# A change to a kernel

A Trainium2 kernel in Tile. Each change is traced through the code before it is run; then its result is given, and at the end why.

## The inputs

From the reference program:

~~~python
D_MODEL = 1024
BATCH = 1
SEQ = 512
DEPTH = 1
DEC_BATCH = 8
DEC_SEQ = 8
PAST_LEN = 1024
PAGE_SIZE = 128
N_DA_HEADS = 4
DA_DK = 64
DA_DV = 128
DA_WIDTH = N_DA_HEADS * DA_DV
QK_WIDTH = N_DA_HEADS * 2 * DA_DK
N_SG_GROUPS = 4
SG_CH = (D_MODEL - DA_WIDTH) // N_SG_GROUPS
SG_WIDTH = N_SG_GROUPS * SG_CH
CHUNK = 128
IN_WIDTH = 2 * QK_WIDTH + DA_WIDTH + 2 * SG_WIDTH
MIX_WIDTH = DA_WIDTH + SG_WIDTH
N_BUCKETS = 32
MAX_DISTANCE = 128
Q_BLOCK = 128
N_EXPERT_GROUPS = 4
EXPERTS_PER_GROUP = 4
N_EXPERTS = N_EXPERT_GROUPS * EXPERTS_PER_GROUP
TOP_K_IN_GROUP = 2
D_EXPERT = 512
N_MOD = 6
EPS = 1e-6
kernel_name = "hymba_diffattn_gmlp_hmoe_step"
_first_inputs = setup_inputs
_narrow_inputs = setup_inputs
~~~

The reference program's inputs, by name, type and shape:

~~~text
x_prompt: float32 [1, 512, 1024]
x_sample: float32 [8, 8, 1024]
c_prompt: float32 [1, 1024]
c_sample: float32 [8, 1024]
cache_k: float32 [80, 1, 128, 4, 128]
cache_v: float32 [80, 1, 128, 4, 128]
page_table: int32 [8, 8]
w_ada: float32 [1, 1024, 6144]
b_ada: float32 [1, 6144]
w_in: float32 [1, 1024, 2560]
w_o: float32 [1, 1024, 1024]
lam_q1: float32 [1, 64]
lam_k1: float32 [1, 64]
lam_q2: float32 [1, 64]
lam_k2: float32 [1, 64]
g_subln: float32 [1, 128]
rel_bias: float32 [32, 4]
g_sg_ln: float32 [1, 4, 128]
b_sg_ln: float32 [1, 4, 128]
w_s: float32 [1, 4, 128, 128]
b_s: float32 [1, 4, 128]
w_rg: float32 [1, 1024, 4]
b_rg: float32 [1, 4]
w_re: float32 [1, 1024, 16]
b_re: float32 [1, 16]
w_gate: float32 [1, 16, 1024, 512]
w_up: float32 [1, 16, 1024, 512]
w_down: float32 [1, 16, 512, 1024]
g_final: float32 [1024]
~~~

## The kernel

This version passes the check below. Parts that the changes do not touch are left out, as marked.

~~~python
import math
from contextlib import ExitStack
import numpy as np
import concourse.bass as bass
import concourse.tile as tile
from concourse import mybir
from concourse._compat import with_exitstack
F32 = mybir.dt.float32
F32R = mybir.dt.float32r
I32 = mybir.dt.int32
AF = mybir.ActivationFunctionType
ALU = mybir.AluOpType
AX = mybir.AxisListType
PSUM = bass.MemoryType.PSUM
DRAM = bass.MemoryType.DRAM
D = 1024
NTOK = 576
EPS = 1e-6
LAM_INIT = 0.8 - 0.6 * math.exp(-0.3 * 0)
NEG = -1e30
WLEN = 1160
W0P = 776
NBIG = 4
NSMALL = 9
NSTAT = 2 * NBIG + NSMALL
NOVER = 24
NJOB = NSTAT + NOVER
AHEAD = 10
HURRY = 4
MAX_EXACT = 16
def _bucket(n):
    n = np.maximum(n, 0)
    nf = np.maximum(n, 1).astype(np.float32)
    large = MAX_EXACT + (np.log(nf / np.float32(MAX_EXACT)) / np.float32(np.log(128 / MAX_EXACT))
                         * np.float32(32 - MAX_EXACT)).astype(np.int32)
    large = np.minimum(large, 31)
    return np.where(n < MAX_EXACT, n, large)
class _Cols:
    def __init__(self):
        self.parts = []
        self.at = {}
        self.n = 0
    def add(self, name, a):
        a = np.asarray(a, np.float32)
        full = np.zeros((128, a.shape[1]), np.float32)
        full[:a.shape[0]] = a
        self.at[name] = (self.n, self.n + a.shape[1], a.shape[0])
        self.parts.append(full)
        self.n += a.shape[1]
def _constants():
# ... lines 51 to 74 left out
    c.add("iota_r", np.tile(i, (128, 1)))
    c.add("iota_j", np.tile(np.arange(NOVER), (128, 1)))
# ... lines 77 to 80 left out
    c.add("iota_e", np.tile(np.arange(16), (128, 1)))
    c.add("rev_e", np.tile(15 - np.arange(16), (128, 1)))
    c.add("pri", np.tile(4 - np.arange(4), (128, 1)))
# ... lines 84 to 94 left out
    d.add("rep", np.tile(np.eye(8), (1, 8)))
# ... lines 96 to 104 left out
_AT, _AT_START, _CONST, _START = _constants()
@with_exitstack
def step_kernel(ctx, tc, a, dbg=None):
# ... lines 108 to 112 left out
    V, A, G, S = nc.vector, nc.scalar, nc.gpsimd, nc.sync
    keep = tc.keep_in_program_order
    def pool(name, bufs=1, stack=ctx, **kw):
        return stack.enter_context(tc.tile_pool(name=name, bufs=bufs, **kw))
# ... lines 117 to 120 left out
    def ring(p, n, tag):
        return lambda name, dt=F32: p.tile([128, n], dt, tag=tag, name=name)
    page = ring(pool("rc", 5), 1024, "c")
# ... lines 124 to 130 left out
    vslot = ring(pool("rv", 5, first), 2048, "v")
    def tiny(shape, name, dt=F32, bufs=4):
        return small_tiles.tile(shape, dt, name=name, bufs=bufs)
    kinds = {}
    def open_banks(**n):
        banks.close()
        kinds.clear()
        for kind, bufs in n.items():
            kinds[kind] = pool("p" + kind, bufs, banks, space=PSUM, reuse_waits="tile")
    def bank(kind, name="bank"):
        kind = kind if kind in kinds else "w"
        return kinds[kind].tile([128, 512], F32, tag=kind, name=name)
    open_banks(acc=4, w=4)
    def rows_of(row, n, parts=128):
        return bass.AP(tensor=row.tensor, offset=row.offset, ap=[[0, parts], [1, n]])
    blob = con.tile([128, _CONST.shape[1]], F32, name="blob")
    startt = vslot("startt")
    def C(name):
        table, at = (startt, _AT_START) if name in _AT_START else (blob, _AT)
        lo, hi, rows = at[name]
        return table[:rows, lo:hi]
    clock, loaded, done, pinned = 0.0, 0.0, {}, False
    def on_pe(op, out, a, *rest, **kw):
        nonlocal clock
        rows, n = out.shape[0], math.prod(out.shape[1:])
        clock += max(n, 32) / 2400 * (1 if a.dtype == F32R else 4 * min(rows, 128) / 128 if rows in (32, 64) else 4 if op is
                                      nc.tensor.matmul else 2)
        ins = op(out, a, *rest, **kw)
        if pinned:
            keep(ins)
    class T:
        matmul = staticmethod(lambda *a, **kw: on_pe(nc.tensor.matmul, *a, **kw))
        transpose = staticmethod(lambda *a, **kw: on_pe(nc.tensor.transpose, *a, **kw))
    def arrival(us):
        nonlocal loaded
        loaded = max(loaded, clock) + us
        return loaded + 2.0
    def in_turn(*streams):
        nonlocal clock
        live = [[g, 0.0] for g in streams]
        while live:
# ... lines 172 to 177 left out
            try:
                wait = next(live[n][0])
                live[n][1] = clock + wait if isinstance(wait, (int, float)) else wait
            except StopIteration:
                del live[n]
# ... lines 183 to 197 left out
    mhalf = con.tile([128, 8], F32, name="mhalf")
    G.memset(mhalf, -0.5)
    def rsqrt(src, parts, n, scale):
        t = tiny([128, 8], "rsq")
        V.tensor_scalar(t[:parts, :n], src, scale, EPS, op0=ALU.mult, op1=ALU.add)
        r = tiny([128, 8], "rsr")
        G.tensor_tensor(r[:parts, :n], t[:parts, :n], mhalf[:parts, :n], op=ALU.pow)
        return r[:parts, :n]
    def split(raw, h, l):
        A.copy(h, raw)
        V.tensor_tensor(l, raw, h, op=ALU.subtract)
# ... lines 209 to 211 left out
    cT = ph.tile([128, 8, 32], F32, name="cT")
# ... lines 213 to 215 left out
    V.tensor_scalar(ce, ce, 1.0, None, op0=ALU.add)
# ... lines 217 to 219 left out
    def ada_rows(banks_, tile_of):
        for k0 in (0, 4):
            ws = [tile_of(k) for k in range(k0, k0 + 4)]
            for cc, pm in enumerate(banks_):
                for g in range(4):
                    T.matmul(pm[32 * g:32 * g + 32, :], cT[:, k0 + g, :], ws[g][:, cc * 512:(cc + 1) * 512],
                             start=(k0 == 0), stop=(k0 > 0))
    modd = dram.tile([4, 65, 1024], F32, name="modd")
# ... lines 228 to 237 left out
        for cc in range(2):
# ... lines 239 to 245 left out
        for cc in range(2):
# ... lines 247 to 254 left out
    MOD = {"g1": 0, "sh2": 1, "sc2": 2, "g2": 3}
    def load_mod(m, nm, sample):
        S.dma_start(m, modd[MOD[nm], :64, :] if sample else rows_of(modd[MOD[nm], 64:65, :], 1024))
        return m
# ... lines 259 to 264 left out
        for k2 in range(2):
# ... lines 266 to 280 left out
    shT = ph.tile([128, 8, 9], F32, name="shT")
    scT = ph.tile([128, 8, 9], F32, name="scT")
    hs = ph.tile([128, 8, 128], F32R, name="hs")
# ... lines 284 to 319 left out
    def mm3(out, x, w, first, last):
        T.matmul(out, x[0], w[0], start=first, stop=False)
        T.matmul(out, x[0], w[1], start=False, stop=False)
        T.matmul(out, x[1], w[0], start=False, stop=last)
    def mm2(out, x, w, first, last):
        T.matmul(out, x, w[0], start=first, stop=False)
        T.matmul(out, x, w[1], start=False, stop=last)
    qTs = ph.tile([128, 4, 64], F32, name="qTs")
    kTs = ph.tile([128, 4, 64], F32, name="kTs")
    vsm = [x.tile([64, 512], F32, name="vsm") for x in (pd, ph)]
    mgs = mid.tile([64, 1024], F32, name="mgs")
    modT = mid.tile([128, 3, 8], F32, name="modT")
    def load_win(c, k2):
        raw = wpage("win")
        S.dma_start(raw.rearrange("p (k f) -> p k f", k=2),
                    w_in[0, k2 * 256:(k2 + 1) * 256, c * 512:(c + 1) * 512].rearrange("(k p) f -> p k f", p=128))
        return raw
    def z_steps(c, done, sample, load, ahead=None):
        acc = [bank("acc") for _ in range(4)]
        sb = bank("x")
        ws = {}
        def prepare(k2):
            if k2 < 4:
                raw = load(c, k2)
                wh, wl = wpage("winh", F32R), wpage("winl", F32R)
                split(raw, wh, wl)
                ws[k2] = [[x[:, k * 512:(k + 1) * 512] for x in (wh, wl)] for k in range(2)]
        prepare(0)
        for k2 in range(4):
# ... lines 349 to 372 left out
        pz, pzs = bank("acc"), bank("acc")
# ... lines 374 to 386 left out
    def key_rows(h, kT):
        pk = bank("w")
        for t in range(4):
            T.transpose(pk[:, t * 128:(t + 1) * 128], kT[:, t * 128:(t + 1) * 128], ident)
        kn = half("kn")
        V.tensor_copy(kn, pk)
        S.dma_start(nk_prompt[0, 0, :, h, :].rearrange("(t p) d -> p t d", p=128),
                    kn.rearrange("p (t d) -> p t d", t=4))
    def attention_tables():
# ... lines 396 to 403 left out
        V.tensor_scalar(lam, lam, LAM_INIT, None, op0=ALU.add)
# ... lines 405 to 409 left out
        bw = dram.tile([4, WLEN], F32, name="bw")
# ... lines 411 to 419 left out
        S.dma_start(hank, bass.AP(tensor=bwt.tensor, offset=bwt.offset + W0P, ap=[[1, 128], [WLEN, 4], [1, 256]]))
# ... lines 421 to 427 left out
        for j in range(2):
            pf = bank("w")
            T.matmul(pf, C("flip"), hank[:, 2 * j:2 * j + 2, :], start=True, stop=True)
            V.tensor_copy(biasP[:, 2 * j:2 * j + 2, :], pf.rearrange("p (h c) -> p h c", h=2))
        S.dma_start(far, rows_of(rel_bias[31:32, :], 4))
        hdv = hd.rearrange("r (p j) -> r j p", j=8)
        for j in range(2):
            pf = bank("w")
            T.matmul(pf, C("seld"), hdv[:, 4 * j:4 * j + 4, :], start=True, stop=True)
            V.tensor_copy(biasD[:, j * 512:(j + 1) * 512], pf)
        V.memset(snew, NEG)
        pf = bank("w")
        T.matmul(pf[:, :8], C("seld"), hdn, start=True, stop=True)
        for b in range(8):
            V.tensor_copy(snew[:, b, 8 * b:8 * b + 8], pf[:, :8])
        S.dma_start(gsub, rows_of(g_subln, 128))
        V.tensor_scalar(gsub, gsub, 1.0 - LAM_INIT, None, op0=ALU.mult)
    lam = ph.tile([128, 1], F32, name="lam")
    nlam = ph.tile([128, 1], F32, name="nlam")
    cfac = pd.tile([128, 1], F32, name="cfac")
    biasP = ph.tile([128, 4, 256], F32, name="biasP")
    far = ph.tile([128, 4], F32, name="far")
    biasD = pd.tile([128, 1024], F32, name="biasD")
    snew = pd.tile([128, 8, 64], F32, name="snew")
    junk = mid.tile([128, 128], F32, name="junk")
    gsub = mid.tile([128, 128], F32, name="gsub")
    kvi = pd.tile([128, 8, 4], I32, name="kvi")
    def page_rows():
        pti = tiny([128, 8], "pti", I32, bufs=1)
        for i in range(8):
            pg_ = page_table[:, i:i + 1]
            S.dma_start(pti[16 * i:16 * i + 16], bass.AP(tensor=pg_.tensor, offset=pg_.offset, ap=[[0, 16], [8, 8]]))
        ptf = tiny([128, 8], "ptf", bufs=1)
        V.tensor_copy(ptf, pti)
        keep(V.scalar_tensor_tensor(kvi, ptf[:, :, None].to_broadcast([128, 8, 4]), 64.0,
                                    C("pid16")[:, None, :].to_broadcast([128, 8, 4]), op0=ALU.mult, op1=ALU.add))
    def gather(t, view, idx):
        G.indirect_dma_start(out=t, out_offset=None, in_=view,
                             in_offset=bass.IndirectOffsetOnAxis(ap=idx, axis=0))
        return t
    ck = cache_k.rearrange("n l (r h j) a d -> (n l r h) (j a d)", r=16, h=4)
    cv = cache_v.rearrange("n l (r h j) a d -> (n l r h) (j a d)", r=16, h=4)
    oacc = mgs[:, :512]
    qbd = pd.tile([128, 8, 4, 32], F32, name="qbd")
    mxn = pd.tile([128, 8], F32, name="mxn")
    def decode_start():
# ... lines 474 to 478 left out
        for b in range(8):
            for h in range(4):
                T.matmul(pn[32 * h:32 * h + 32, b * 64:(b + 1) * 64], qbd[:, b, h, :], kTs[:, h, :],
                         start=True, stop=True)
        V.tensor_tensor(snew, pn.rearrange("p (b k) -> p b k", b=8), snew, op=ALU.add)
        V.reduce_max(mxn, snew, axis=AX.X)
# ... lines 485 to 491 left out
    def decode_all():
        kr, vr = ([[None] * 4 for _ in range(8)] for _ in range(2))
        def fetch(t, slot, view, b, ns):
            if b < 8:
                for n in ns:
                    t[b][n] = gather(slot("kvraw"), view, kvi[:, b, n:n + 1])
                    done["kv", b, n, view is cv] = arrival(1.46)
        def scores(b, hf, P):
            yield ("kv", b, 2 * hf + 1, False)
            sp = bank("s")
            for pair in range(2):
                kts = []
                for h in (2 * pair, 2 * pair + 1):
                    pk = bank("w")
                    for j in range(4):
                        T.transpose(pk[:, j * 128:(j + 1) * 128],
                                    kr[b][2 * hf + j // 2][:, (j % 2) * 512 + h * 128:(j % 2) * 512 + (h + 1) * 128], ident)
                    kts.append(half("ktr"))
                    (V.tensor_copy if h % 2 else A.copy)(kts[-1], pk)
                yield 1.1
                for h in (2 * pair, 2 * pair + 1):
                    T.matmul(sp[32 * h:32 * h + 32, :], qbd[:, b, h, :], kts[h % 2], start=True, stop=True)
                yield 0.0
            V.tensor_tensor(P[:, hf * 512:(hf + 1) * 512], sp, biasD[:, hf * 512:(hf + 1) * 512], op=ALU.add)
            fetch(kr, kslot, ck, b + 1, (2 * hf, 2 * hf + 1))
            if hf == 0:
                fetch(vr, vslot, cv, b + 1, (0, 1))
        def softmax(b, P):
            Pn = tiny([128, 64], "Pn", bufs=2)
            mx = tiny([128, 1], "mxd")
            V.reduce_max(mx, P, axis=AX.X)
            V.tensor_scalar(mx, mx, mxn[:, b:b + 1], -1.0, op0=ALU.max, op1=ALU.mult)
            sm = tiny([128, 2], "smd")
            A.activation(P, P, AF.Exp, bias=mx, accum_out=sm[:, 0:1])
            A.activation(Pn, snew[:, b, :], AF.Exp, bias=mx, accum_out=sm[:, 1:2])
            st = tiny([128, 1], "std")
            V.tensor_tensor(st, sm[:, 0:1], sm[:, 1:2], op=ALU.add)
            V.reciprocal(st, st)
            cb = tiny([128, 32], "cbd", bufs=2)
            V.tensor_scalar(cb, C("cmask"), st, cfac, op0=ALU.mult, op1=ALU.mult)
            done["P", b] = clock + 5.5
            return P, Pn, cb
        def values(b, P, Pn, cb):
            yield ("P", b)
            pa = bank("s")
            for j in range(8):
                T.matmul(pa[:, j * 32:(j + 1) * 32], P[:, j * 128:(j + 1) * 128], cb, start=True, stop=True)
            T.matmul(pa[:64, 256:288], Pn, cb, start=True, stop=True)
            aT = half("aTd")
            A.copy(aT[:, :256], pa[:, :256])
            V.tensor_copy(aT[:64, 256:288], pa[:64, 256:288])
            yield 0.9
            yield ("kv", b, 3, True)
            po = bank("s")
            for j in range(8):
                g = j % 4
                T.matmul(po[32 * g:32 * g + 32, :], aT[:, j * 32:(j + 1) * 32],
                         vr[b][j // 2][:, (j % 2) * 512:(j % 2 + 1) * 512], start=(j < 4), stop=(j >= 4 and g > 0))
            T.matmul(po[0:32, :], aT[:64, 256:288], vsm[0], start=False, stop=True)
            om = half("omd")
            V.tensor_tensor(om.rearrange("p (h d) -> p h d", h=4), po.rearrange("p (h d) -> p h d", h=4),
                            C("hmask")[:, :, None].to_broadcast([128, 4, 128]), op=ALU.mult)
            fetch(vr, vslot, cv, b + 1, (2, 3))
            yield 1.2
            pq = bank("s")
            T.matmul(pq[:64, :], C("selo")[:, 56 - 8 * b:120 - 8 * b], om, start=True, stop=True)
            if b == 0:
                V.tensor_copy(oacc, pq[:64, :])
            else:
                V.tensor_tensor(oacc, pq[:64, :], oacc, op=ALU.add)
        fetch(kr, kslot, ck, 0, range(4))
        fetch(vr, vslot, cv, 0, range(4))
        before = None
        for b in range(8):
            P = page("Pd")
            yield from scores(b, 0, P)
            if before:
                yield from values(b - 1, *before)
            yield from scores(b, 1, P)
            before = softmax(b, P)
        yield from values(7, *before)
        done["decoded"] = clock + 1.0
    def subln(o, p):
        b3 = [p, 4, 128]
        o3 = o.rearrange("p (h d) -> p h d", h=4)
        va = tiny([128, 4], "va")
        for h in range(4):
            A.activation(junk[:p], o3[:, h, :], AF.Square, accum_out=va[:p, h:h + 1])
        rs = rsqrt(va[:p], p, 4, 1.0 / 128)
        V.tensor_tensor(o3, o3, rs[:, :, None].to_broadcast(b3), op=ALU.mult)
        V.tensor_tensor(o3, o3, gsub[:p, None, :].to_broadcast(b3), op=ALU.mult)
    def prompt_scores(h, i, qT, kT):
        n = (i + 1) * 128
        near = min(n, 256)
        P = page("Pp").rearrange("p (m k) -> p m k", m=2)
        outs = [bank("w")[:, :n] for m in range(2)]
        for m in range(2):
            r = slice(64 * m, 64 * m + 64)
            T.matmul(outs[m], qT[r, i * 128:(i + 1) * 128], kT[r, :n], start=True, stop=True)
        for m in range(2):
            V.tensor_tensor(P[:, m, n - near:n], outs[m][:, n - near:n], biasP[:, h, 256 - near:], op=ALU.add)
            if n > near:
# ... lines 594 to 605 left out
    def prompt_values(h, i, P, zv, o):
        n = (i + 1) * 128
        pa = bank("w")
        for j in range(i + 1):
            T.transpose(pa[:, j * 128:(j + 1) * 128], P[:, 0, j * 128:(j + 1) * 128], ident)
        aT = half("aTp")
        (A.copy if i % 2 else V.tensor_copy)(aT[:, :n], pa[:, :n])
        po = bank("w")
        for j in range(i + 1):
            T.matmul(po[:, :128], aT[:, j * 128:(j + 1) * 128],
                     zv[:, j, h * 128:(h + 1) * 128], start=(j == 0), stop=(j == i))
        A.copy(o[:, i, h * 128:(h + 1) * 128], po[:, :128])
    gln = ph.tile([128, 512], F32, name="gln")
    bln = ph.tile([128, 512], F32, name="bln")
    wsT = ph.tile([128, 4, 128], F32, name="wsT")
    bsT = ph.tile([128, 4], F32, name="bsT")
    sgr = ph.tile([64, 36], F32, name="sgr")
    bd = ph.tile([64, 4, 8, 8], F32, name="bd")
# ... lines 624 to 637 left out
    def gate_tables():
# ... lines 639 to 649 left out
        pw = bank("w")
        T.matmul(pw[:, :4], bs, ident[:4, :4], start=True, stop=True)
        V.tensor_copy(bsT, pw[:, :4])
        sgin = tiny([8, 36], "sgin", bufs=1)
        V.tensor_copy(sgin[:, 0:32].rearrange("p (g i) -> p g i", g=4), wsT[0:8, :, 0:8])
        V.tensor_copy(sgin[:, 32:36], bsT[0:8, :])
        pw = bank("w")
        T.matmul(pw[:64, :36], C("rep"), sgin, start=True, stop=True)
        V.tensor_copy(sgr, pw[:64, :36])
        for g in range(4):
            V.tensor_tensor(bd[:, g], sgr[:, 8 * g:8 * g + 8][:, None, :].to_broadcast([64, 8, 8]),
                            C("bm")[:, :, None].to_broadcast([64, 8, 8]), op=ALU.mult)
    def gating(zvs, zu):
        for g in range(4):
            pg = bank("acc")
            T.matmul(pg, wsT[:, g, :], zvs[:, :, g * 128:(g + 1) * 128], start=True, stop=True)
            V.scalar_tensor_tensor(zu[:, :, g * 128:(g + 1) * 128], pg.rearrange("p (t c) -> p t c", t=4),
                                   bsT[:, g:g + 1], zu[:, :, g * 128:(g + 1) * 128], op0=ALU.add, op1=ALU.mult)
            yield 0.0
        pg = bank("acc")
        for g in range(4):
            T.matmul(pg[:64, g * 128:(g + 1) * 128], bd[:, g].rearrange("p b i -> p (b i)"),
                     vsm[1][:, g * 128:(g + 1) * 128], start=True, stop=True)
        for g in range(4):
            us = mgs[:, 512 + g * 128:512 + (g + 1) * 128]
            V.scalar_tensor_tensor(us, pg[:64, g * 128:(g + 1) * 128], sgr[:, 32 + g:33 + g], us,
                                   op0=ALU.add, op1=ALU.mult)
    wr = mid.tile([128, 8, 20], F32, name="wr")
    br = mid.tile([128, 20], F32, name="br")
    wk = mid.tile([128, 8, 32], F32, name="wk")
    V.memset(wk[:, :, 20:32], 0.0)
    lg0 = mid.tile([128, 20], F32, name="lg0")
    L = mid.tile([128, 5, 20], F32, name="L")
    h2d = dram.tile([NTOK, 1024], F32, name="h2d")
    x1d = dram.tile([NTOK, 1024], F32, name="x1d")
    def rows_at(o):
        return slice(128 * o, min(128 * o + 128, NTOK)), (128 if o < 4 else 64)
    def x_rows(o):
        return x_sample.rearrange("b q d -> (b q) d") if o == 4 else x_prompt[0, o * 128:(o + 1) * 128]
    def router_tables():
        wge = half("wge")
        wg0, we0 = wge[:, :32].rearrange("p (k g) -> p k g", k=8), wge[:, 32:160].rearrange("p (k g) -> p k g", k=8)
        S.dma_start(wg0, w_rg[0].rearrange("(p k) g -> p k g", k=8))
        S.dma_start(we0, w_re[0].rearrange("(p k) g -> p k g", k=8))
        V.tensor_copy(wr[:, :, 0:4], wg0)
        V.tensor_copy(wr[:, :, 4:20], we0)
        S.dma_start(br[:, 0:4], rows_of(b_rg, 4))
        S.dma_start(br[:, 4:20], rows_of(b_re, 16))
        S.dma_start(wk[:, :, 0:4], w_rg[0].rearrange("(k p) g -> p k g", p=128))
        S.dma_start(wk[:, :, 4:20], w_re[0].rearrange("(k p) g -> p k g", p=128))
    def load_x(o, x):
        S.dma_start(x[:rows_at(o)[1]], x_rows(o))
        return x
    def mix_transposed(mg, m):
        for x in m:
            x.append(pslot("m", F32R))
        for k in range(4):
            pm = bank("acc")
            for t in range(4):
                T.transpose(pm[:, t * 128:(t + 1) * 128], mg[:, t, k * 128:(k + 1) * 128], ident)
            split(pm, *(x[-1][:, k * 512:(k + 1) * 512] for x in m))
            yield 0.0
    def out_weights(j):
        raw, wh, wl = wpage("wo"), wpage("woh", F32R), wpage("wol", F32R)
        S.dma_start(raw.rearrange("p (k f) -> p k f", k=8), w_o[0, :, j * 128:(j + 1) * 128].rearrange("(k p) f -> p k f", p=128))
        split(raw, wh, wl)
        return wh, wl
    def out_cols(j, w, m, xs_, zT):
        px, pz = bank("acc"), bank("acc")
# ... lines 719 to 728 left out
        A.activation(z, pz, AF.Copy, scale=modT[:, 0, j:j + 1])
        V.tensor_tensor(z, z, px, op=ALU.add)
    def router_prompt():
        pl = bank("w")
        for k in range(8):
            T.matmul(pl[:, :20], modT[:, 1, k:k + 1].to_broadcast([128, 128]), wk[:, k, :20], start=(k == 0), stop=(k == 7))
        V.tensor_tensor(lg0, pl[:, :20], br, op=ALU.add)
        V.tensor_tensor(wk, wk, modT[:, 2, :, None].to_broadcast([128, 8, 32]), op=ALU.mult)
    def second_prompt(k2, xs_, zT, ss, sc2):
        cs = slice(k2 * 512, (k2 + 1) * 512)
        sq = wpage("sq2")[:, :512]
        pms = []
        for o in range(4):
            pm = bank("acc")
            for k in range(4):
                T.transpose(pm[:, k * 128:(k + 1) * 128], zT[k2][:, k * 512 + o * 128:k * 512 + (o + 1) * 128], ident)
            V.tensor_tensor(xs_[o][:, cs], pm, sc2[:, cs], op=ALU.mult)
            A.activation(sq, pm, AF.Square, accum_out=ss[:, o, k2:k2 + 1])
            pms.append(pm)
            yield 0.0
        pl = bank("s")
        for k in range(4):
            T.matmul(pl[32 * k:32 * k + 32, :], wk[:, 4 * k2 + k, :], zT[k2][:, k * 512:(k + 1) * 512],
                     start=True, stop=True)
        if k2:
            V.tensor_tensor(lgT[0], pl, lgT[0], op=ALU.add)
        else:
            lgT.append(half("lgT"))
            V.tensor_copy(lgT[0], pl)
        for o in range(4):
            x1 = half("x1")
            A.copy(x1, pms[o])
            S.dma_start(x1d[rows_at(o)[0], cs], x1)
    def logits_prompt(ss):
        sr = tiny([128, 4], "ssr", bufs=1)
        V.tensor_tensor(sr, ss[:, :, 0], ss[:, :, 1], op=ALU.add)
        r = rsqrt(sr, 128, 4, 1.0 / D)
        pl = bank("x")
        for o in range(4):
            T.matmul(pl[:, 20 * o:20 * o + 20], lgT[0][:, o * 128:(o + 1) * 128], C("selg"), start=True, stop=True)
        s4 = [128, 4, 20]
        lg = L[:, 0:4, :]
        V.tensor_tensor(lg, pl[:, :80].rearrange("p (t e) -> p t e", t=4), r[:, :, None].to_broadcast(s4), op=ALU.mult)
        V.tensor_tensor(lg, lg, lg0[:, None, :].to_broadcast(s4), op=ALU.add)
        return r
    def norm_prompt(o, x, r, sh2):
        hp = wpage("h2p")
        A.mul(x, x, r[:, o:o + 1])
        G.tensor_tensor(hp.rearrange("t (k d) -> t d k", k=8), x.rearrange("t (d k) -> t d k", k=8),
                        sh2.rearrange("t (d k) -> t d k", k=8), op=ALU.add)
        S.dma_start(h2d[rows_at(o)[0], :], hp)
    def second_sample(wo, x, g1, sc2, sh2):
        mT = half("msT")
        load_x(4, x)
        pm = bank("w")
        for k in range(8):
            T.transpose(pm[:, k * 64:(k + 1) * 64], mgs[:, k * 128:(k + 1) * 128], ident[:64, :64])
        A.copy(mT, pm)
        yield 1.0
        pz = bank("w")
        for k in range(8):
            for cc in range(2):
                T.matmul(pz[64 * cc:64 * cc + 64, :], mT[:, k * 64:(k + 1) * 64],
                         wo[k // 2][:, (k % 2) * 1024 + cc * 512:(k % 2) * 1024 + cc * 512 + 512],
                         start=(k == 0), stop=(k == 7))
            yield 0.0
        hi = half("zhi")
        A.copy(hi[:64], pz[64:128, :])
        for cc, z in enumerate((pz[:64], hi[:64])):
            cs = slice(cc * 512, (cc + 1) * 512)
            tm = half("gm")
            V.tensor_tensor(tm[:64], z, g1[:, cs], op=ALU.mult)
            V.tensor_tensor(x[:64, cs], x[:64, cs], tm[:64], op=ALU.add)
        rows, p = rows_at(4)
        S.dma_start(x1d[rows, :], x[:p])
        h2, hp = page("h2"), page("h2p")
        s2 = tiny([128, 1], "ss2")
        A.activation(h2[:p], x[:p], AF.Square, accum_out=s2[:p])
        r = rsqrt(s2[:p], p, 1, 1.0 / D)
        V.scalar_tensor_tensor(h2[:p], x[:p], r, sc2[:p], op0=ALU.mult, op1=ALU.mult)
        V.tensor_tensor(hp[:p].rearrange("t (k d) -> t d k", k=8), h2[:p].rearrange("t (d k) -> t d k", k=8),
                        sh2[:p].rearrange("t (d k) -> t d k", k=8), op=ALU.add)
        S.dma_start(h2d[rows, :], hp[:p])
        yield 8.5
        hT = h2.rearrange("p (k t) -> p k t", k=8)
        for k2 in range(2):
            pm = bank("w")
            for k in range(4):
                kk = k2 * 4 + k
                T.transpose(pm[:, k * p:(k + 1) * p], hp[:p, kk * 128:(kk + 1) * 128], ident[:p, :p])
            A.copy(hT[:, k2 * 4:k2 * 4 + 4, :p], pm[:, :4 * p].rearrange("p (k t) -> p k t", k=4))
        yield 1.2
        pl = bank("x")
        for k in range(8):
            T.matmul(pl[:p, :20], hT[:, k, :p], wr[:, k, :], start=(k == 0), stop=(k == 7))
        V.tensor_tensor(L[:p, 4, :], pl[:p, :20], br[:p], op=ALU.add)
    M = mid.tile([128, 5, 16], F32, name="M")
    V.memset(M, 0.0)
    cum = mid.tile([128, 6, 16], F32, name="cum")
    V.memset(cum[:, 0, :], 0.0)
    E = mid.tile([128, 2, 5, 16], F32, name="E")
    V.memset(E[64:128, :, 4, :], 0.0)
    wts = con.tile([128, 5, 2], F32, name="wts")
    def route(P, t0, n):
        ts_ = slice(t0, t0 + n)
        lg = L[:P, ts_].rearrange("p t (r e) -> p t r e", e=4)
        def tl(shape, name):
            return tiny([128, 5] + shape, name, bufs=1)[:P, ts_]
        def first_max(v, rows, name):
            b4 = [P, n, rows, 4]
            m, mm, eq = tl([rows], name + "m"), tl([rows], name + "x"), tl([rows, 4], name + "e")
            V.reduce_max(m, v, axis=AX.X)
            V.tensor_tensor(eq, v, m[:, :, :, None].to_broadcast(b4), op=ALU.is_equal)
            V.tensor_tensor(eq, eq, C("pri")[:P, None, None, :].to_broadcast(b4), op=ALU.mult)
            V.reduce_max(mm, eq, axis=AX.X)
            V.tensor_tensor(eq, eq, mm[:, :, :, None].to_broadcast(b4), op=ALU.is_equal)
            return m, eq
        m1, o1 = first_max(lg, 5, "r1")
        og = o1[:, :, 0, :]
        le2 = tl([4, 4], "le2")
        V.scalar_tensor_tensor(le2, o1[:, :, 1:5, :], NEG, lg[:, :, 1:5, :], op0=ALU.mult, op1=ALU.add)
        m2, o2 = first_max(le2, 4, "r2")
        sh = [P, n, 4, 4]
        for j, o in ((0, o1[:, :, 1:5, :]), (1, o2)):
            V.tensor_tensor(E[:P, j, ts_, :].rearrange("p t (g e) -> p t g e", g=4),
                            og[:, :, :, None].to_broadcast(sh), o, op=ALU.mult)
        V.tensor_tensor(M[:P, ts_, :], E[:P, 0, ts_, :], E[:P, 1, ts_, :], op=ALU.add)
        d = tl([4], "rd")
        V.tensor_tensor(d, lg[:, :, 0, :], m1[:, :, 0:1].to_broadcast([P, n, 4]), op=ALU.subtract)
        A.activation(d, d, AF.Exp)
        gp = tl([], "gp")
        V.reduce_sum(gp, d, axis=AX.X)
        V.reciprocal(gp, gp)
        d2, e2 = tl([4], "rd2"), tl([], "e2")
        V.tensor_tensor(d2, m2, m1[:, :, 1:5], op=ALU.subtract)
        V.tensor_tensor(d2, d2, og, op=ALU.mult)
        V.reduce_sum(e2, d2, axis=AX.X)
        A.activation(e2, e2, AF.Exp)
        rr = tl([], "rr")
        V.tensor_scalar(rr, e2, 1.0, None, op0=ALU.add)
        V.reciprocal(rr, rr)
        V.tensor_tensor(wts[:P, ts_, 0], rr, gp, op=ALU.mult)
        V.tensor_tensor(wts[:P, ts_, 1], wts[:P, ts_, 0], e2, op=ALU.mult)
        for t in range(t0, t0 + n):
            V.tensor_tensor(cum[:, t + 1, :], cum[:, t, :], M[:, t, :], op=ALU.add)
    s16 = [128, 16, 16]
    def st(shape, name, dt=F32):
        return mid.tile(shape, dt, name=name)
    work16 = mid.tile(s16, F32, name="work16")
    rank, base, cap = (st([128, 16], n) for n in ("rank", "base", "cap"))
    idxw = con.tile([128, 16, 2], I32, name="idxw")
    idxo = con.tile([128, NOVER, 2], I32, name="idxo")
    toti = con.tile([128, 1], I32, name="toti")
    NCOL = (NSTAT, NOVER)
    idxt, idxd = ([con.tile([128, n], I32, name=f"{x}{i}") for i, n in enumerate(NCOL)] for x in ("idxt", "idxd"))
    fixed = con.tile([128, NSTAT], F32, name="fixed")
    FAR = 128.0 * NJOB
    def positions():
        pp = bank("x")
        T.matmul(pp[:, :80], C("before"), M.rearrange("p t e -> p (t e)"), start=True, stop=False)
        T.matmul(pp[:, :80], ones, cum[:, 0:5].rearrange("p t e -> p (t e)"), start=False, stop=True)
        T.matmul(pp[:, 80:96], ones, cum[:, 5, :], start=True, stop=True)
        pos = tiny([128, 6, 16], "pos", bufs=2)
        V.tensor_copy(pos, pp[:, :96].rearrange("p (t e) -> p t e", e=16))
        return pos
    def pair_rows(slot, ncol, ring):
        se = tiny([128, 2, 5, 16], "se", bufs=1)
        V.tensor_tensor(se, E, slot[:, None].to_broadcast([128, 2, 5, 16]), op=ALU.mult)
        slots, sjf, srf = (tiny([128, 2, 5], x, bufs=1) for x in ("slots", "sjf", "srf"))
        V.reduce_sum(slots, se, axis=AX.X)
        sj = tiny([128, 2, 5], "sj", I32, bufs=1)
        V.tensor_copy(sj, slots)
        V.tensor_scalar(sj, sj, 7, None, op0=ALU.logical_shift_right)
# ... lines 902 to 904 left out
        for t, k in ((0, 4), (4, 1)):
            orow = ring("orow").rearrange("p (j t r) -> p j t r", j=2, t=4)[:, :, :k]
            sh = [128, 2, k, 128]
            V.tensor_tensor(orow, C("iota_r")[:, None, None, :].to_broadcast(sh),
                            srf[:, :, t:t + k, None].to_broadcast(sh), op=ALU.is_equal)
            ojob = tiny([128, 2, 4, NOVER], "ojob", bufs=1)[:, :, :k, :ncol]
            sh = [128, 2, k, ncol]
            V.tensor_tensor(ojob, C("iota_j")[:, None, None, :ncol].to_broadcast(sh),
                            sjf[:, :, t:t + k, None].to_broadcast(sh), op=ALU.is_equal)
            V.tensor_tensor(ojob, ojob, C("pair").rearrange("p (j t) -> p j t", j=2)[:, :, t:t + k, None]
                            .to_broadcast(sh), op=ALU.mult)
            for m in range(k):
                p = 64 if t == 4 else 128
                for j in range(2):
                    T.matmul(pp[:, :ncol], orow[:p, j, m], ojob[:p, j, m],
                             start=(t + m + j == 0), stop=(t + j == 5))
        return pp[:, :ncol]
    def write_lists(pair, i):
        n = NCOL[i]
        pd1, pd2 = (tiny([128, 24], x, bufs=1)[:, :n] for x in ("pd1", "pd2"))
        V.tensor_scalar(pd1, pair, float(NTOK), -float(NTOK), op0=ALU.is_gt, op1=ALU.mult)
        V.scalar_tensor_tensor(pd1, pair, -1.0, pd1, op0=ALU.add, op1=ALU.add)
        V.tensor_scalar(idxt[i], pd1, 0.0, None, op0=ALU.max)
        V.tensor_scalar(pd2, pair, 0.0, C("trash"), op0=ALU.is_equal, op1=ALU.mult)
        V.scalar_tensor_tensor(idxd[i], pair, -1.0, pd2, op0=ALU.add, op1=ALU.add)
    def order_experts():
        pos = positions()
        count = pos[:, 5, :]
        key = st([128, 16], "key")
        V.scalar_tensor_tensor(key, count, 16.0, C("rev_e"), op0=ALU.mult, op1=ALU.add)
        V.tensor_tensor(work16, key[:, None, :].to_broadcast(s16), key[:, :, None].to_broadcast(s16), op=ALU.is_gt)
        V.reduce_sum(rank, work16, axis=AX.X)
        V.tensor_tensor(work16, rank[:, None, :].to_broadcast(s16), C("iota_e")[:, :, None].to_broadcast(s16),
                        op=ALU.is_equal)
        V.tensor_tensor(work16, work16, C("iota_e")[:, None, :].to_broadcast(s16), op=ALU.mult)
        eid = st([128, 16], "eid")
        V.reduce_sum(eid, work16, axis=AX.X)
        V.scalar_tensor_tensor(idxw, eid[:, :, None].to_broadcast([128, 16, 2]), 256.0,
                               C("pid2")[:, None, :].to_broadcast([128, 16, 2]), op0=ALU.mult, op1=ALU.add)
        big = st([128, 16], "big")
        V.tensor_scalar(big, rank, float(NBIG), None, op0=ALU.is_lt)
        V.tensor_scalar(base, rank, float(NBIG), None, op0=ALU.min)
        V.tensor_tensor(base, base, rank, op=ALU.add)
        V.tensor_scalar(base, base, 128.0, None, op0=ALU.mult)
        V.tensor_scalar(cap, rank, float(NBIG + NSMALL), 64.0, op0=ALU.is_lt, op1=ALU.mult)
        V.scalar_tensor_tensor(cap, big, 192.0, cap, op0=ALU.mult, op1=ALU.add)
        yield 7.5
        slot = tiny([128, 5, 16], "slot", bufs=1)
        s5 = [128, 5, 16]
        V.tensor_tensor(slot, pos[:, :5], cap[:, None, :].to_broadcast(s5), op=ALU.is_ge)
        V.scalar_tensor_tensor(slot, slot, FAR, pos[:, :5], op0=ALU.mult, op1=ALU.add)
        V.tensor_tensor(slot, slot, base[:, None, :].to_broadcast(s5), op=ALU.add)
        V.tensor_copy(fixed, pair_rows(slot, NSTAT, modt))
        write_lists(fixed, 0)
    def list_over():
# ... lines 960 to 963 left out
        V.tensor_scalar(nj, over, 0.0, None, op0=ALU.is_gt)
# ... lines 965 to 972 left out
        V.reduce_sum(ob, work16, axis=AX.X)
        tot = st([128, 1], "tot")
        V.reduce_sum(tot, nj, axis=AX.X)
        V.tensor_copy(toti, tot)
        yield
        slot = tiny([128, 5, 16], "slot", bufs=1)
        s5 = [128, 5, 16]
        V.tensor_tensor(slot, pos[:, :5], cap[:, None, :].to_broadcast(s5), op=ALU.is_lt)
        V.scalar_tensor_tensor(slot, slot, FAR, pos[:, :5], op0=ALU.mult, op1=ALU.add)
        shift = st([128, 16], "shift")
        V.scalar_tensor_tensor(shift, ob, 128.0, cap, op0=ALU.mult, op1=ALU.subtract)
        V.tensor_tensor(slot, slot, shift[:, None, :].to_broadcast(s5), op=ALU.add)
        write_lists(pair_rows(slot, NOVER, page), 1)
        yield
        oe = st([128, 16], "oe")
        V.tensor_tensor(oe, ob, nj, op=ALU.add)
# ... lines 989 to 994 left out
        V.tensor_tensor(ge, ge, le2, op=ALU.mult)
        V.tensor_tensor(ge, ge, C("iota_e")[:, None, :].to_broadcast(s24), op=ALU.mult)
        oeid = st([128, NOVER], "oeid")
        V.reduce_sum(oeid, ge, axis=AX.X)
        V.scalar_tensor_tensor(idxo, oeid[:, :, None].to_broadcast([128, NOVER, 2]), 256.0,
                               C("pid2")[:, None, :].to_broadcast([128, NOVER, 2]), op0=ALU.mult, op1=ALU.add)
    yd = dram.tile([2 * NTOK + 128, 1024], F32, name="yd")
# ... lines 1002 to 1006 left out
    def load_half(r, n):
        slot = {"p": pslot, "v": vslot}[raw_order[len(raws) % 12]]
        raws[r, n] = gather(slot("wraw"), (wgv, wuv, wdv)[n // 2], idxw[:, r, n % 2:n % 2 + 1])
    def load_tokens(j, p):
        xg = page("xg")
        G.indirect_dma_start(out=xg[:p], out_offset=None, in_=h2d[:, :],
                             in_offset=bass.IndirectOffsetOnAxis(ap=idxt[0][:p, j:j + 1], axis=0))
        return xg
    def put(y, j, p):
        G.indirect_dma_start(out=yd[:, :], out_offset=bass.IndirectOffsetOnAxis(ap=idxd[0][:p, j:j + 1], axis=0),
                             in_=y[:p], in_offset=None)
    def halves(raw):
        out = []
        for q in range(2):
            h, l = wpage("weh", F32R), wpage("wel", F32R)
            split(raw[:, q * 1024:(q + 1) * 1024], h, l)
            out.append((h, l))
        return out
    def big_job(r, js):
# ... lines 1026 to 1029 left out
        for xg in xgs:
            xh, xl = act1("xh", F32R), act1("xl", F32R)
            for k2 in range(2):
# ... lines 1033 to 1037 left out
                split(px, xh[:, o], xl[:, o])
            xs2.append((xh, xl))
        pz = [[], []]
        for j in range(2):
# ... lines 1042 to 1052 left out
        for b in range(n):
# ... lines 1054 to 1058 left out
            for k in range(4):
                T.transpose(phh[:, k * 128:(k + 1) * 128], he[:, k * 128:(k + 1) * 128], ident)
            ehl = act0("ehl", F32R)
            split(phh, ehl[:, :512], ehl[:, 512:])
            es.append(ehl)
        for hf in range(2):
            yield
# ... lines 1066 to 1068 left out
            for k in range(2):
                kk = 2 * hf + k
                for b in range(n):
                    for cc in range(2):
                        mm3(py[b][cc], [es[b][:, o + kk * 128:o + (kk + 1) * 128] for o in (0, 512)],
                            [x[:, cc * 512:(cc + 1) * 512] for x in w[k]], kk == 0, kk == 3)
        ys = [page("y") for _ in range(n)]
        for b in range(n):
            for cc in range(2):
                (A.copy if cc else V.tensor_copy)(ys[b][:, cc * 512:(cc + 1) * 512], py[b][cc])
        yield
        for b in range(n):
            put(ys[b], js[b], 128)
        yield
    def small_job(r, j):
# ... lines 1084 to 1109 left out
        py = bank("acc")
        for k in range(4):
            for cc in range(2):
                T.matmul(py[64 * cc:64 * cc + 64, :], eT[:, k * 64:(k + 1) * 64],
                         raws[r, 4 + k // 2][:, (k % 2) * 1024 + cc * 512:(k % 2) * 1024 + cc * 512 + 512],
                         start=(k == 0), stop=(k == 3))
        y = page("y")
        V.tensor_copy(y[:64, :512], py[0:64, :])
        A.copy(y[:64, 512:], py[64:128, :])
# ... lines 1119 to 1123 left out
    for q in range(4):
        next(first_steps[q])
        if q < 2:
            wins.append(load_win(2, q))
    first_z = z_steps(2, lambda t, pz, ev: ev(zv[:, t, :], pz), vsm[0], lambda c, k2: wins[k2])
    for q in range(4):
        next(first_steps[q])
        modulate(q)
        if q > 0:
            next(first_z)
            if q < 3:
                wins.append(load_win(2, q + 1))
    zv = pslot("zv").rearrange("p (t f) -> p t f", t=4)
    for _ in first_z:
# ... lines 1138 to 1157 left out
    first.close()
    kslot = ring(pool("rk", 4, decode), 1024, "k")
    vslot = ring(pool("rv", 6, decode), 1024, "v")
    decode_start()
    for i in range(4):
        prompt_values(3, i, held[i], zv, mgA)
    def bulk():
        nonlocal late, modt, mods
        zvs = pslot("zvs").rearrange("p (t f) -> p t f", t=4)
        zu = pslot("zu").rearrange("p (t f) -> p t f", t=4)
        yield from z_steps(4, lambda t, pz, ev: ev(zvs[:, t, :], pz), vsm[1], load_win, True)
        norms = [lambda t=t: lnorm(zvs[:, t, :], 128) for t in range(4)] + [lambda: lnorm(vsm[1], 64)]
        norms += [lambda t=t: subln(mgA[:, t, :], 128) for t in range(4)]
        for n, wait in enumerate(z_steps(3, lambda t, pz, ev: ev(zu[:, t, :], pz), mgs[:, 512:], load_win, True)):
            if n % 3 == 2 and norms:
                norms.pop(0)()
            yield wait
        S.dma_start(nsgv_sample.rearrange("b l q g c -> (b l q) (g c)"), vsm[1])
        m = [[], []]
        yield from mix_transposed(mgA, m)
        yield from gating(zvs, zu)
        early.close()
        late = ctx.enter_context(ExitStack())
        modt = ring(pool("mx", 5, late, side="right", reuse_waits="tile"), 1024, "m")
        mods = [load_mod(modt(nm), nm, False) for nm in ("sc2", "sh2")]
        x1 = pslot("x1")
        xr.extend(load_x(o, x) for o, x in enumerate((x1[:, :1024], x1[:, 1024:], modt("x1"), modt("x1"))))
        ws = [out_weights(0)]
        yield from mix_transposed(zu, m)
        zT.extend([pslot("zT"), pslot("zT")])
        for j in range(8):
            if j < 7:
                ws.append(out_weights(j + 1))
            yield from out_cols(j, ws[j], m, xr, zT)
            if j == 5:
                yield from second_prompt(0, xr, zT, ss, mods[0])
        done["projected"] = clock
        done["last"] = clock + 1.4
    def load_wo():
        for k2 in range(4):
            wo.append(vslot("wo"))
            S.dma_start(wo[k2].rearrange("p (k f) -> p k f", k=2),
                        w_o[0, k2 * 256:(k2 + 1) * 256, :].rearrange("(k p) f -> p k f", p=128))
        done["wo"] = arrival(11.7)
    def prompt_chain():
        yield "last"
        yield from second_prompt(1, xr, zT, ss, mods[0])
        r = logits_prompt(ss)
        route(128, 0, 4)
        for o in range(4):
            norm_prompt(o, xr[o], r, mods[1])
        yield 8.0
        yield "sampled"
        lists = order_experts()
        wait = next(lists)
        for rn in plan[:HURRY]:
            load_half(*rn)
        yield wait
        for _ in lists:
            pass
    def sample_chain():
        nonlocal vslot, act0
        yield "decoded"
        decode.close()
        vslot = ring(pool("rv", 5, rv), 2048, "v")
        act0 = ring(pool("ra0", 3, decode, reuse_waits="tile"), 1024, "a")
        load_wo()
        g1, sc2, sh2 = (load_mod(act0(nm)[:64], nm, True) for nm in ("g1", "sc2", "sh2"))
        subln(oacc, 64)
        yield "wo"
        yield from second_sample(wo, page("x1s"), g1, sc2, sh2)
        route(64, 4, 1)
        done["sampled"] = clock
    def spread(nb, ns):
        n = nb + ns - 3
        return "".join("b" if i < n and (i + 1) * nb // n > i * nb // n else "s" for i in range(nb + ns))
    plan, used, keys, at = [], [], {}, 0
    for r in range(NBIG):
        small = list(range(NBIG + NSMALL * r // NBIG, NBIG + NSMALL * (r + 1) // NBIG))
        jobs = {"b": [(r, (n,)) for n in range(6)], "s": [(q, ns) for q in small for ns in ((0, 2), (1, 3), (4, 5))]}
        for c in spread(6, 3 * len(small)):
            q, ns = jobs[c].pop(0)
            keys.setdefault(q, []).append(at)
            plan += [(q, n) for n in ns]
            used += [at] * len(ns)
            at += 1
    late = modt = mods = act0 = None
    zT, xr, wo, lgT = [], [], [], []
    ss = tiny([128, 4, 2], "ss2p", bufs=1)
    rv = ctx.enter_context(ExitStack())
    open_banks(acc=4, w=2, s=1, x=1)
    in_turn(sample_chain(), prompt_chain(), decode_all(), bulk())
    if dbg is not None:
        for nm, t_ in (("L", L), ("idxt", idxt[1]), ("idxo", idxo), ("toti", toti)):
            if nm in dbg:
                S.dma_start(dbg[nm], t_)
    events = []
    def add(key, fn):
        events.append((key, len(events), fn))
    def add_job(gen, keys):
        step = lambda: next(gen)
        add(keys[0] - 4.4, step)
        add(keys[0] - 1.4, step)
        for k in keys:
            add(k, step)
        add(keys[-1] + 1.6, step)
    for q, ks in keys.items():
        add_job(big_job(q, (2 * q, 2 * q + 1)) if q < NBIG else small_job(q, q + NBIG), ks)
    more = list_over()
    for n in range(5):
# ... lines 1268 to 1272 left out
    def until(key):
        while events and events[-1][0] < key:
            events.pop()[2]()
# ... lines 1276 to 1278 left out
    until(at - 3)
    ends = [vslot("end") for _ in range(4)]
    ends = [e[:, c:c + 1024] for e in ends for c in (0, 1024)]
    gf, g2p, g2s, x1 = ends[0], ends[1], ends[2], ends[3:]
    S.dma_start(gf, rows_of(g_final, 1024))
    load_mod(g2p, "g2", False)
    load_mod(g2s[:64], "g2", True)
    for o in range(5):
        rows, p = rows_at(o)
# ... lines 1288 to 1293 left out
    lp = ctx.enter_context(tc.tile_pool(name="loop", bufs=1, reuse_waits="tile"))
    fin = ring(pool("fin", 10, reuse_waits="tile"), 1024, "y")
    nover = nc.values_load(toti[0:1, 0:1], min_val=0, max_val=NOVER)
    with tc.For_i(0, nover, 1) as i:
        io = lp.tile([128, 4], I32, name="io")
# ... lines 1299 to 1301 left out
        xg = lp.tile([128, 1024], F32, name="lxg")
        G.indirect_dma_start(out=xg, out_offset=None, in_=h2d[:, :],
                             in_offset=bass.IndirectOffsetOnAxis(ap=io[:, 2:3], axis=0))
        lxT = lp.tile([128, 1024], F32, name="lxT")
        for k2 in range(2):
# ... lines 1307 to 1311 left out
        def stream(view, hf):
            return gather(lp.tile([128, 2048], F32, name="lraw", bufs=2), view, io[:, hf:hf + 1])
        pz = []
        for view in (wgv, wuv):
            pz.append(bank("acc"))
            for hf in range(2):
                raw = stream(view, hf)
# ... lines 1319 to 1322 left out
        sg = lp.tile([128, 512], F32, name="lsg")
# ... lines 1324 to 1331 left out
        py = [bank("ms"), bank("ms")]
        for hf in range(2):
            raw = stream(wdv, hf)
            for k in range(2):
                kk = 2 * hf + k
                for cc in range(2):
                    T.matmul(py[cc], sg[:, kk * 128:(kk + 1) * 128],
                             raw[:, k * 1024 + cc * 512:k * 1024 + cc * 512 + 512],
                             start=(kk == 0), stop=(kk == 3))
        for cc in range(2):
            (A.copy if cc else V.tensor_copy)(lxT[:, cc * 512:(cc + 1) * 512], py[cc])
        G.indirect_dma_start(out=yd[:, :], out_offset=bass.IndirectOffsetOnAxis(ap=io[:, 3:4], axis=0),
                             in_=lxT, in_offset=None)
    def finish(o):
# ... lines 1346 to 1352 left out
        yield
        keep(G.tensor_tensor(y0, y0, (g2s if o == 4 else g2p)[:p], op=ALU.mult))
        yield
        keep(V.tensor_tensor(x, x, y0, op=ALU.add))
        s3 = tiny([128, 1], "s3", bufs=5)
        A.activation(y1, x, AF.Square, accum_out=s3[:p])
        yield
        r = rsqrt(s3[:p], p, 1, 1.0 / D)
        yield
        keep(V.scalar_tensor_tensor(y0, x, r, gf[:p], op0=ALU.mult, op1=ALU.mult))
        S.dma_start(y_sample.rearrange("b q d -> (b q) d") if o == 4 else y_prompt[0, o * 128:(o + 1) * 128], y0)
        yield
    tiles = [finish(o) for o in range(5)]
# ... lines 1366 to 1371 left out
_INS = ['x_prompt', 'x_sample', 'c_prompt', 'c_sample', 'cache_k', 'cache_v', 'page_table', 'w_ada', 'b_ada',
        'w_in', 'w_o', 'lam_q1', 'lam_k1', 'lam_q2', 'lam_k2', 'g_subln', 'rel_bias', 'g_sg_ln', 'b_sg_ln',
        'w_s', 'b_s', 'w_rg', 'b_rg', 'w_re', 'b_re', 'w_gate', 'w_up', 'w_down', 'g_final']
_OUTS = [((1, 512, 1024), 'float32'), ((8, 8, 1024), 'float32'), ((1, 1, 512, 4, 128), 'float32'),
         ((1, 1, 512, 4, 128), 'float32'), ((8, 1, 8, 4, 128), 'float32'), ((8, 1, 8, 4, 128), 'float32'),
         ((8, 1, 8, 4, 128), 'float32')]
def kernel(**inputs):
# ... lines 1379 to 1384 left out
    for name, a in given:
        arrays[f"in_{name}_dram"] = a
        args.append(nc.dram_tensor(f"in_{name}_dram", a.shape, mybir.dt.from_np(a.dtype), kind="ExternalInput").ap())
    for i, (shape, dtype) in enumerate(_OUTS):
        dt = mybir.dt.from_np(np.dtype(dtype))
        args.append(nc.dram_tensor(f"out_{i}_dram", shape, dt, kind="ExternalOutput").ap())
# ... lines 1391 to 1395 left out
~~~

## The check

Each version is built for the chip and then run in the instruction-level simulator with its race detector on. The run must end, and the outputs must be finite and agree with the reference within bounds. A version can fail by a data race, a semaphore race, a deadlock, NaN or inf, wrong values, a read of memory that it has not written, or a refusal by the build. The simulator fills memory that was never written with NaN and refuses most reads of bytes that still belong to an earlier tile. Tile gives a tile its slot at its first write; tiles of one tag take their slots in the order in which the code first writes them, while other ready work may be reordered; a deadlock over slots is found when the kernel is built.

## Change 1, to the kernel above

~~~diff
--- before.py
+++ after.py
@@ -569,6 +569,8 @@
                 yield from values(b - 1, *before)
             yield from scores(b, 1, P)
             before = softmax(b, P)
+        for k in range(8):
+            load_wo(k, kslot if k < 4 else vslot)
         yield from values(7, *before)
         done["decoded"] = clock + 1.0
     def subln(o, p):
@@ -785,13 +787,12 @@
             T.transpose(pm[:, k * 64:(k + 1) * 64], mgs[:, k * 128:(k + 1) * 128], ident[:64, :64])
         A.copy(mT, pm)
         yield 1.0
+        yield ("wo", 7)
         pz = bank("w")
         for k in range(8):
             for cc in range(2):
-                T.matmul(pz[64 * cc:64 * cc + 64, :], mT[:, k * 64:(k + 1) * 64],
-                         wo[k // 2][:, (k % 2) * 1024 + cc * 512:(k % 2) * 1024 + cc * 512 + 512],
+                T.matmul(pz[64 * cc:64 * cc + 64, :], mT[:, k * 64:(k + 1) * 64], wo[k][:, cc * 512:(cc + 1) * 512],
                          start=(k == 0), stop=(k == 7))
-            yield 0.0
         hi = half("zhi")
         A.copy(hi[:64], pz[64:128, :])
         for cc, z in enumerate((pz[:64], hi[:64])):
@@ -1193,12 +1194,10 @@
                 yield from second_prompt(0, xr, zT, ss, mods[0])
         done["projected"] = clock
         done["last"] = clock + 1.4
-    def load_wo():
-        for k2 in range(4):
-            wo.append(vslot("wo"))
-            S.dma_start(wo[k2].rearrange("p (k f) -> p k f", k=2),
-                        w_o[0, k2 * 256:(k2 + 1) * 256, :].rearrange("(k p) f -> p k f", p=128))
-        done["wo"] = arrival(11.7)
+    def load_wo(k, slot):
+        wo.append(slot("wo"))
+        S.dma_start(wo[k], w_o[0, k * 128:(k + 1) * 128, :])
+        done["wo", k] = arrival(1.46)
     def prompt_chain():
         yield "last"
         yield from second_prompt(1, xr, zT, ss, mods[0])
@@ -1218,14 +1217,12 @@
     def sample_chain():
         nonlocal vslot, act0
         yield "decoded"
+        g1, sc2, sh2 = (load_mod(t(nm)[:64], nm, True) for nm, t in (("g1", page), ("sc2", page), ("sh2", modt)))
+        subln(oacc, 64)
+        yield from second_sample(wo, page("x1s"), g1, sc2, sh2)
         decode.close()
         vslot = ring(pool("rv", 5, rv), 2048, "v")
         act0 = ring(pool("ra0", 3, decode, reuse_waits="tile"), 1024, "a")
-        load_wo()
-        g1, sc2, sh2 = (load_mod(act0(nm)[:64], nm, True) for nm in ("g1", "sc2", "sh2"))
-        subln(oacc, 64)
-        yield "wo"
-        yield from second_sample(wo, page("x1s"), g1, sc2, sh2)
         route(64, 4, 1)
         done["sampled"] = clock
     def spread(nb, ns):
~~~

### Trace

1. The hunks in order.
 - `decode_all`: eight `load_wo(k, kslot if k < 4 else vslot)` calls go between `softmax(7)` and `values(7)`; tags "k" (4 slots) and "v" (6 slots).
 - `second_sample`: adds `yield ("wo", 7)`, reads `wo[k][:, cc * 512:...]`, and drops a `yield 0.0` per k.
 - `load_wo`: one 128-row block per call, key `("wo", k)`.
 - `sample_chain`: g1 and sc2 now come from `page`, sh2 from `modt`; `subln` and `second_sample` run before `decode.close()` and the two new pools.

2. Shapes and names. Does a block fit its tile? When `decode_all` runs, `kslot` is `ring(pool("rk", 4, decode), 1024, "k")` and `vslot` is the `decode` one, `ring(pool("rv", 6, decode), 1024, "v")`; the 2048-wide ring is bound only after `second_sample`. So `wo[k]` is [128, 1024] and the source `w_o[0, k*128:(k+1)*128, :]` is [128, 1024]. `load_wo` and `wo` are bound before `in_turn` starts the generators. Shapes agree.

3. Values. Before, `wo[k // 2]` held rows k2*256 + k*128 + p, and half k % 2 was the row block k. Now `wo[k]` is row block k directly. For k=0, cc=0 the operand is rows 0..127, columns 0..511; for k=5, cc=1 rows 640..767, columns 512..1023; for k=7 rows 896..1023. The stationary `mT[:, k*64:(k+1)*64]` is the transpose of `mgs` columns k*128 onward, so the contraction matches. Outputs stay at `pz[0:64]` and `pz[64:128]`, with start at k=0 and stop at k=7. The two chains share a bank but write disjoint quadrants; by the Trainium skill's PSUM page, `first_mm` clears a bank times the quadrants written, so neither clears the other. All operands are float32 in SBUF. The product is the same.

4. "k" slots. Gathers for b=7 are issued from `scores(6, 0)` and `scores(6, 1)`; batch 7 fills all four slots. `scores(7, 0)` and `scores(7, 1)` transpose out of them and precede `load_wo` in the code. `fetch(kr, ..., 8, ...)` is stopped by `if b < 8`. So `wo[0..3]` wait only for transposes already written. No cycle there.

5. "v" slots, six of them. The gathers for b=0..7 are tiles 0..31; `wo[4..7]` are tiles 32..35. Tiles 26 and 27 are `vr[6][2]` and `vr[6][3]`, read in `values(6)`, which runs between the two score halves of b=7. So `wo[4]` and `wo[5]` get slots freed there. `wo[6]` and `wo[7]` need two tiles of `vr[7]`, whose readers in `values(7)` come later in the code. Is that a cycle? `values(7)` reads P, Pn, cb, `vr[7]` and `vsm[0]`, writes "s" banks and half tiles, and takes no "v" or "k" slot. The last v gathers, `fetch(vr, vslot, cv, 7, (2, 3))`, are in `values(6)`, before the loads, so no gather queues behind them. The loads wait on the matmuls and the matmuls wait on nothing the loads write. `aTd` and `omd` share their ring with tiles such as "x1", whose stores are also on SP, but a store that is ready may be put ahead of a load that has no slot. It closes as a one-way wait.

6. The keys. `done["wo", 7] = arrival(1.46)` is set under the tuple that `yield ("wo", 7)` names, the same form as `("kv", b, n, False)`. The old `yield "wo"` is gone together with its writer. `in_turn` is partly left out, but the tuple form is already served. Data order does not rest on it: Tile tracks each DMA write to `wo[k]` against the matmul that reads it. The removed `yield 0.0` affects only interleaving.

7. "c" slots, five. The sample chain takes g1, sc2, x1s, h2, h2p: exactly five. The last Pd tile is read in `values(7)`, before "decoded". `second_prompt` takes `wpage` and `half`; `norm_prompt` takes `wpage`; `order_experts` follows "sampled" and its `pair_rows` uses `modt`. `load_tokens` and `list_over` come after. Nothing else in the printed code takes a page inside the chain, and five distinct slots need no mutual release. The first 64 partitions of g1 and sc2 are loaded, and `[:64]` or `[:p]` is what is read. This fits.

8. "m" slots, five. `bulk` holds sc2, sh2 and two x1 tiles, which is four; the sample sh2 is the fifth. The first `orow` comes in `order_experts`, after `yield "sampled"` and after `norm_prompt`, so readers of all five precede it in the code. No cycle closes.

9. Is `modt` bound when `sample_chain` evaluates `("sh2", modt)`? It starts as None and is set in `bulk` after `gating` and `early.close()`. Were "decoded" met first, the call would fail while building. The printed order: `done["decoded"]` follows 64 gathers budgeted at 1.46 each, about 93 on the arrival clock, while bulk runs two `z_steps`, `mix_transposed` and `gating`. The choice among streams is in the omitted part of `in_turn`, so this cannot be fixed numerically. A second consideration: `second_sample` reads all of `mgs`, whose columns from 512 are finished in `gating`, which immediately precedes the binding. The old chain also had to come after that point in the code, though it waited about 13.7 longer for `wo`. The printed lines show no definite early arrival; this remains the main residual risk.

10. Moving `decode.close()`. `wo` lives in `decode` pools and is last read by the `pz` matmuls, before the close now. Does anything need the new `vslot` or `act0` earlier? `load_half` runs in `prompt_chain` only after "sampled", set after both are bound. `act0` serves `big_job`, run after `in_turn`. `subln(oacc, 64)` uses `mid` tiles and tiny tiles. The new pools have the same sizes and start after the same close, so peak space does not grow. The DMA writes and later reuse of the region are ordered by Tile's tracking.

11. Weighing. Slots, shapes, keys and values all close. The riskiest new access is `wo[6]` and `wo[7]` taking "v" slots still held by `vr[7]`; it is closed because `values(7)` needs no slot or data from those loads. The one open point is whether `modt` is bound before "decoded", which rests on unprinted stream selection; a miss there would be a build failure. The forecast is that the version passes.

Verdict before the run: it passes the check (chance of passing: 73 in 100).

### Result

The version read memory that it had not written, or went out of bounds.

~~~text
RuntimeError: Attempt to read data for sbuf tensor cum_269 (id: 74) accessed memory that's uninitialized
~~~

## Trying a fix

The message names an uninitialized read of `cum`; `cum_269` and id 74 are tile labels. `route` writes `cum[:, t + 1, :]` from `cum[:, t, :]`, and only `cum[:, 0, :]` is memset. `route(128, 0, 4)` writes columns 1 to 4; `route(64, 4, 1)` reads column 4. The change drops `yield "wo"` and loads `wo` earlier, so the sample chain likely reaches `route(64, 4, 1)` before `route(128, 0, 4)`, which stands behind "last". No key orders the two calls. A repair can build the running sum after both masks. `positions` is its only printed reader, and `order_experts` starts after "sampled" and after the prompt's route. Summing there needs no new wait between chains. The other printed `route` outputs are slices that belong to one call.

~~~diff
--- before.py
+++ after.py
@@ -871,6 +871,4 @@
         V.tensor_tensor(wts[:P, ts_, 0], rr, gp, op=ALU.mult)
         V.tensor_tensor(wts[:P, ts_, 1], wts[:P, ts_, 0], e2, op=ALU.mult)
-        for t in range(t0, t0 + n):
-            V.tensor_tensor(cum[:, t + 1, :], cum[:, t, :], M[:, t, :], op=ALU.add)
     s16 = [128, 16, 16]
     def st(shape, name, dt=F32):
@@ -930,4 +928,6 @@
         V.scalar_tensor_tensor(idxd[i], pair, -1.0, pd2, op0=ALU.add, op1=ALU.add)
     def order_experts():
+        for t in range(5):
+            V.tensor_tensor(cum[:, t + 1, :], cum[:, t, :], M[:, t, :], op=ALU.add)
         pos = positions()
         count = pos[:, 5, :]
~~~

All five masks in `M` are traced before the loop, so every `cum` column is written before it is read, in whichever order the chains route. The five additions and their operands are unchanged, and no tile or slot is added. The remaining risk is a second fault of the new order that this read hid, such as a race, or a reader of `cum` in left-out lines. The build already ended, so a slot deadlock is unlikely. Chance of passing: 85 in 100.

The patched version passed the check.

The pass confirms that summing in `order_experts` closes the read; the patched version was not run on a chip. It cures the fault, keeps the prefetch and adds no wait between the chains. Its price is that all five sums are traced only after "sampled". The try calls `positions` the "only printed reader" of `cum`; in the failing version `route` also reads `cum[:, t, :]`. Another mend would be a key set after `route(128, 0, 4)` and awaited before `route(64, 4, 1)`, which adds a wait between the chains.

## Why change 1 failed

By the code, the generators trace instructions in the order in which `in_turn` resumes them, and Tile orders a read only after writes already traced. Before the change, `load_wo()` ran after "decoded" and `yield "wo"` waited on `arrival(11.7)`, which likely put the prompt route first. That was estimated time, not a key. After the change the sample route was traced first. The choice among streams lies in left-out lines of `in_turn`, but the message bears it out: column 4, read in `route(64, 4, 1)`, is the only part of `cum` that a printed read can meet unwritten. On a chip (not run) stale bytes would enter `cum[:, 5, :]`, hence `count` and the expert ranks: real harm.

The trace in hindsight. No step visited `route`. Step 6 dismissed the deleted `yield 0.0` with "affects only interleaving", and step 10 moved past `route(64, 4, 1)` checking only pools. Interleaving is the trace order, and it decides which write a read can see. Step 9 did see that the old chain waited about 13.7 longer, but applied this only to `modt`.

Following `cum` was enough: `t0 = 4` reads an index whose only writer is the other chain, and the keys "decoded" and ("wo", 7) say nothing of that writer.

Step 9's `modt` suspicion did not occur: a program was built and run, and the patched version keeps that line. The slot conclusions of steps 4, 5, 7 and 8 hold on recount, but step 5 misnumbered its tiles: in the order of the fetches tiles 26 and 27 are `vr[7][0]` and `vr[7][1]`, and `vr[6][2]` and `vr[6][3]` are tiles 28 and 29. No cycle follows, because the readers of tiles 26 to 31, in `values(6)` and `values(7)`, need nothing from the loads. Step 11's claim that the values close was wrong.

To carry over. When a change removes or advances a wait in one of several interleaved generators, list each tile that one generator reads and another writes, and find what makes the write be traced before the read, be it a key or a place in the code; a margin in estimated time is no order.
